# A change to a kernel

A Trainium2 kernel in raw Bass. Each change is traced through the code before it is run; then its result is given, and at the end why.

## The inputs

From the reference program:

~~~python
D_MODEL = 1024
BATCH = 1
SEQ = 512
DEPTH = 1
EPS = 1e-6
POOL_WINDOWS = (2, 4, 8, 16)
POOL_GROUPS = 4
POOL_WIDTH = D_MODEL // 2
POOL_GROUP_DIM = POOL_WIDTH // POOL_GROUPS
DN_HEADS = 8
DN_HEAD_DIM = 128
DN_WIDTH = DN_HEADS * DN_HEAD_DIM
CONV_WIDTH = 4
CHUNK = 64
PEER_HEADS = 8
N_KEYS = 128
N_EXPERTS = N_KEYS * N_KEYS
PEER_TOPK = 16
PEER_HALF = 128
PEER_QUERY_DIM = 2 * PEER_HALF
PEER_BLOCK = 64
SPLIT_POINTS = (
    POOL_WIDTH,
    POOL_WIDTH + 3 * DN_WIDTH,
    POOL_WIDTH + 4 * DN_WIDTH,
    POOL_WIDTH + 4 * DN_WIDTH + DN_HEADS,
    POOL_WIDTH + 4 * DN_WIDTH + 2 * DN_HEADS,
    POOL_WIDTH + 4 * DN_WIDTH + 2 * DN_HEADS + D_MODEL,
)
IN_COLS = POOL_WIDTH + 4 * DN_WIDTH + 2 * DN_HEADS + 2 * D_MODEL
HEAD_DIM = 64
NSA_HEADS = 8
NSA_KV_HEADS = 2
SWA_HEADS = 8
SWA_KV_HEADS = 2
CMP_BLOCK = 32
CMP_STRIDE = 16
CMP_HIDDEN = 256
SLC_BLOCK = 64
N_SELECT = 16
NSA_WINDOW = 512
SWA_WINDOW = 128
Q_BLOCK = 128
RMS_EPS = 1e-6
NEG = -1e30
def setup_inputs(seed=0):
    out = dict(first_inputs(seed))
    for name, value in second_inputs(seed + 1).items():
        if name != "x":
            out[name + "_2"] = value
    return out
def setup_inputs(seed=0):
    import zlib
    import numpy as np
    out = dict(_drawn_inputs(seed))
    spreads = {}
    factors = {'b_ada_2': 4.03, 'g_post_2': 2.67, 'pe_cmp_k_2': 64.0, 'pe_cmp_v_2': 8.0}
    for name, (base, spread) in spreads.items():
        noise = np.random.default_rng([zlib.crc32(name.encode()), seed]).standard_normal(out[name].shape)
        drawn = base * np.exp(spread * noise) if base else spread * noise
        out[name] = __import__('jax').numpy.asarray(drawn.astype(out[name].dtype))
    for name, factor in factors.items():
        out[name] = (out[name] * factor).astype(out[name].dtype)
    return out
~~~

## The kernel

This version passes the check below. Parts that the changes do not touch are left out, as marked.

~~~python
import numpy as np
import concourse.bass as bass
from concourse import mybir
from contextlib import ExitStack
D = 1024
S = 512
P = 128
KT = D // P
TT = S // P
HEADS = 8
HD = 128
TOPK = 16
RING = 8
EPS = 1e-6
EXPERTS_A = 128
# ... lines 16 to 40 left out
STREAM = {}
# ... lines 42 to 45 left out
    STREAM[_n] = _at
# ... lines 47 to 53 left out
def program(nc, x_in, stream, params_in, consts_in, keys_in, out):
# ... lines 55 to 58 left out
    hidden_dram = nc.dram_tensor("hidden", [EXPERTS_A, P, S], f32).ap()
    gate_dram = nc.dram_tensor("gate_matrix", [CD, P, EXPERTS_A, BLOCK_T], f32).ap()
    with ExitStack() as ctx:
# ... lines 62 to 70 left out
        ring = sb("ring", RING * 1024)[:, :].rearrange("p (s n) -> p s n", s=RING)
        RS = sb("rstd", S)
        small = sb("small", 1024)
        work_at = -(-nc.sbuf_base // 32) * 32
        work = sb("work", 31600)
        ps = ctx.enter_context(nc.psum_tensor("ps", [P, 8, 512], f32))
# ... lines 77 to 97 left out
        XT = view(acts, 0, KT, S)
        XN = view(acts, KT * S, KT, S)
# ... lines 100 to 107 left out
        w_mix, w_ffn, w_final, w_mid, w_sum, w_post = (sm.take(KT) for x in range(6))
# ... lines 109 to 138 left out
        PICK_AT = r2.at
        keys = r2.take(16, P)
        SC, SC2, CAND2 = r2.take(2, TT, P), r2.take(TT, P), r2.take(TT, 128)
        V1, I1 = r2.take(TT, 16, TOPK), r2.take(TT, 16, TOPK)
        BITS = r2.take(4, 512)
        assert r2.at == PICK_AT + 8192
        PICK = [nc.alloc_sbuf_tensor_at(f"pick_{z}", [P, TOPK * 512], mybir.dt.bfloat16, offset=work_at + 4 * (PICK_AT + 4096 * z))[:, :]
                .rearrange("p (j n) -> p j n", j=TOPK) for z in range(2)]
        CAND, I1F = r2.take(TT, 128), r2.take(TT, 16, TOPK)
        CAND_FLAT = CAND.rearrange("p c n -> p (c n)")
        TOP, POS, PF = r2.take(TT, 8, TOPK), r2.take(TT, 8, TOPK), r2.take(2, TT, 8, TOPK)
        GSUM = r2.take(TT, 8)
        IDENT_H = nc.alloc_sbuf_tensor_at("ident_half", [P, P], mybir.dt.bfloat16, offset=work_at + 4 * r2.at)[:, :]
# ... lines 152 to 155 left out
        def split_at(name, base, at, *dims):
            t = nc.alloc_sbuf_tensor_at(name, [P, int(np.prod(dims))], mybir.dt.float32r, offset=base + 4 * at)
            return view(t, 0, *dims)
        XH, XL = split_at("x_hi", work_at, 0, KT, S), split_at("x_lo", work_at, 4096, KT, S)
        DH, RING_LO = split_at("down_hi", work_at, 28672, 2, 1024), split_at("ring_lo", ring_at, 0, RING, 1024)
# ... lines 161 to 166 stand in the diff
        GG = view(work, 24576, 2, CD, GROUP, BLOCK_T)
        ROW, YTOK = view(work, 0, ROWS, 1024), view(work, ROWS * 1024, 1024)
        HID_L, W_L = view(work, ROWS * 1024 + 1024, P), view(work, ROWS * 1024 + 1024 + P, P)
# ... lines 170 to 176 left out
        X_LO = split_at("xn_lo", acts_at, KT * S, KT, S)
        W_NEXT1 = split_at("w_hi_1_next", work_at, 20 * S, 1024)
        X_HI1, W_HI1 = split_at("xn_hi_1", acts_at, 0, KT, S), split_at("w_hi_1", work_at, IN_HI, 2, 1024)
        BA_HI, BA_LO = split_at("ba_hi", work_at, IN_HI + 2048, KT * 16), split_at("ba_lo", work_at, IN_HI + 2176, KT * 16)
# ... lines 181 to 185 left out
        W_NEXT2 = split_at("w_hi_2_next", work_at, r5.at + KT * S + 2048, 1024)
# ... lines 187 to 198 left out
        w_loaded = [sem(f"w_loaded_{s}") for s in range(RING)]
        tile_done = sem("tile_done")
        bank_free = [sem(f"bank_free_{b}") for b in range(4)]
# ... lines 202 to 205 left out
        norm_sq, norm_acc, norm_sum, norm_part = sem("norm_sq"), sem("norm_acc"), sem("norm_sum"), sem("norm_part")
# ... lines 207 to 229 left out
        sc_done, sc_ready, topk_done, cand_ready = (sem(n) for n in (
            "sc_done", "sc_ready", "topk_done", "cand_ready"))
        cand_used, picked, ident_half = sem("cand_used"), sem("picked"), sem("ident_half_ready")
# ... lines 233 to 242 left out
        x_hi, x_lo, prod_done = (sem(n) for n in ("x_hi", "x_lo", "prod_done"))
# ... lines 244 to 252 left out
        tile_hi, tile_lo, ba_hi, ba_lo = sem("tile_hi"), sem("tile_lo"), sem("ba_hi"), sem("ba_lo")
# ... lines 254 to 282 left out
        DOWN0, UP0 = STREAM["experts"], STREAM["experts"] + EXPERTS_A
        def up_bank(d):
            return 7 - d
        def fill_seq(f):
            return STREAM["fill_0"] if f == 0 else STREAM["fill_1"] if f == 1 else STREAM["fill_2"] + f - 2
        def in2_seq(t):
            return STREAM["w_in_2"] + t if t < 25 else fill_seq(t - 25)
        def filled_in(u, places):
            return [4 + (3 * u + p) // KT for p in places if (3 * u + p) % KT == KT - 1]
        def nth(base, later):
# ... lines 293 to 301 stand in the diff
        X_IN, X_DELTA, X_MERGED, X_IN2, X_ATTN, X_MERGED2 = range(6)
        block = ctx.enter_context(nc.Block())
        @block.sync
        def _(sp):
            sp.wait_ge(x_part[3], 16)
            for s in range(RING):
                sp.dma_start(ring[:, s, :], stream[s, :, :]).then_inc(w_loaded[s], 16)
                if s == 2:
                    sp.dma_start(consts[:, 2 * P:], consts_in[:, 2 * P:]).then_inc(consts_loaded, 16)
            e0 = STREAM["experts"]
            na, nd = STREAM["ada"], STREAM["dn_up"]
            for a, b, at in ((RING, na, RING), (na, nd, na + 32), (nd, e0, na), (e0, e0 + RING, e0)):
                with sp.Fori(0, (b - a) // RING) as i:
                    for s in range(RING):
                        sp.wait_ge(tile_done, i * RING + (a - RING + s + 1))
                        sp.dma_start(ring[:, s, :], stream[ds(i * RING + (at + s), 1), :, :]
                                     .rearrange("o p n -> p (o n)")).then_inc(w_loaded[s], 16)
# ... lines 319 to 328 left out
            with sp.Fori(0, 15) as p:
                for s in range(RING):
                    sp.wait_ge(tile_done, p * RING + (DOWN0 + s + 1))
                    sp.dma_start(ring[:, s, :], stream[ds(p * 16 + (e0 + 16 + s - (4 if s < 4 else 0)), 1), :, :]
                                 .rearrange("o p n -> p (o n)")).then_inc(w_loaded[s], 16)
                    store_hidden(s, p)
            for s in range(RING):
                sp.wait_ge(tile_done, DOWN0 + 120 + s + 1)
                sp.dma_start(ring[:, s, :], stream[e0 + 8 + s + (0 if s < 4 else 4), :, :]).then_inc(w_loaded[s], 16)
# ... lines 338 to 345 left out
            with sp.Fori(0, 14) as p:
                for s in range(RING):
                    sp.wait_ge(tile_done, p * RING + (UP0 + s + 1))
                    sp.dma_start(ring[:, s, :], stream[ds(p * 16 + (e0 + 24 + s + (0 if s < 4 else 4)), 1), :, :]
                                 .rearrange("o p n -> p (o n)")).then_inc(w_loaded[s], 16)
# ... lines 351 to 353 left out
            for s in range(RING):
                sp.wait_ge(tile_done, UP0 + 112 + s + 1)
                sp.dma_start(ring[:, s, :], stream[e0 + 248 + s, :, :]).then_inc(w_loaded[s], 16)
# ... lines 357 to 366 left out
            for n in range(STREAM["w_in_2"], N_STREAM):
# ... lines 368 to 375 left out
                sp.dma_start(ring[:, n % RING, :], stream[dram_of(n), :, :]).then_inc(w_loaded[n % RING], 16)
# ... lines 377 to 380 left out
            for k in range(KT):
# ... lines 382 to 385 left out
                sp.dma_start(out[:, k * S:(k + 1) * S], XT[:, k, :]).then_inc(out_written, 16)
            sp.wait_ge(out_written, 16 * KT)
        @block.gpsimd
        def _(pool):
# ... lines 390 to 398 left out
            for g in range(4):
                pool.wait_ge(bank_free[g], 1)
# ... lines 401 to 452 left out
            for d in range(KT):
                pool.wait_ge(bank_free[d % 4], (60 + d) // 4 + 1)
                g_.tensor_tensor(XN[:, d, :], GT[:, d, :], GT[:, 8 + d, :], ALU.add).then_inc(merged, 1)
            add_squares(SQ1, norm_sq, SQ_FFN, norm_acc)
# ... lines 457 to 463 stand in the diff
                g_.tensor_tensor(CAND[:, :, 64:112].rearrange("p c (a b) -> p c a b", a=12),
                                 over(a[:, :, 4:16], 3, 4), over(b[:, :, 0:4], 2, 12), ALU.add).then_inc(cand_ready, 1)
            with pool.Fori(0, ND // 16) as j:
# ... lines 467 to 499 left out
            for m in range(108, 113):
                pool.wait_ge(bank_free[m % 4], m // 4 + 1)
# ... lines 502 to 516 left out
            for d in range(KT):
                pool.wait_ge(bank_free[(121 + d) % 4], (121 + d) // 4 + 1)
                g_.tensor_tensor(XN[:, d, :], GT2[:, d, :], GT2[:, 8 + d, :], ALU.add).then_inc(merged, 1)
            add_squares(SQ1, norm_sq, SQ_POST, norm_acc)
            pool.wait_ge(final_part, KT)
            for k in range(1, KT, 2):
                pool.wait_ge(post_mul, k + 1)
                g_.tensor_tensor(XT[:, k, :], XT[:, k, :], ZZ[:, k, :], ALU.add).then_inc(out_odd, 1)
            pool.wait_ge(dup_done, 64)
        @block.scalar
        def _(act):
# ... lines 528 to 534 left out
            def tile_high(n0, t, dst, i=None, own=None):
                n, later = n0 + t, 0 if i is None else i
                act.wait_ge(w_loaded[n % RING], later * 16 + 16 * (n // RING + 1))
                if t >= 2 and own is None:
                    act.wait_ge(tile_done, later * 8 + (n - 1))
                nc.scalar.activation(dst[:, t % 2, :] if own is None else own, ring[:, n % RING, :], ACT.Copy)\
                    .then_inc(tile_hi, 1)
            def x_high(k, src, dst):
                nc.scalar.activation(dst[:, k, :], src[:, k, :], ACT.Copy).then_inc(xn_hi, 1)
# ... lines 544 to 597 left out
            for u in range(16):
# ... lines 599 to 601 left out
                take(36 + u, GT[:, u, :], ACT.Sigmoid).then_inc(bank_free[u % 4], 1)
# ... lines 603 to 623 left out
            for r in range(HEADS // 2):
# ... lines 625 to 639 left out
                def ktok(p, h, s, b):
                    act.wait_ge(dT[p].sem, dT[p].done(r, "turn"))
                    nc.scalar.activation(four(s.kt), ps[:, b, :], ACT.Copy).then_inc(dA[p].sem, 1)
# ... lines 643 to 649 left out
                def lts(p, h, s, b):
                    act.wait_ge(dT[p].sem, dT[p].done(r, "lt"))
                    nc.scalar.activation(four(s.df), ps[:, b + 2, :], ACT.Copy).then_inc(dA[p].sem, 1)
# ... lines 653 to 658 left out
                for l in range(1, LEVELS):
                    def x(p, h, s, b):
                        act.wait_ge(dT[p].sem, dT[p].done(r, f"x{l}"))
                        nc.scalar.activation(four(s.x), ps[:, b, :], ACT.Copy).then_inc(dA[p].sem, 1)
                    each(x)
                for c in range(TT):
                    def vn(p, h, s, b):
                        act.wait_ge(dT[p].sem, dT[p].done(r, f"v{c}"))
                        nc.scalar.activation(s.vn, ps[:, b + 1, 0:P], ACT.Copy).then_inc(dA[p].sem, 1)
# ... lines 668 to 684 left out
            act.dma_start(view(acts, 0, KT * S), x_in).then_inc(x_loaded, 16)
            act.wait_ge(tile_done, nd)
            for p0 in ADA_PART:
# ... lines 688 to 693 stand in the diff
                    tile_high(nd, t + 2, W_HID)
                if t == KT - 1:
                    tile_high(nd, t + 3, W_HID, None, W_NEXTD)
                if t < KT:
                    act.wait_ge(merged, t + 1)
                    x_high(t, XN, M_HI1)
                else:
# ... lines 701 to 706 stand in the diff
                act.wait_ge(norm_part, KT + k + 1)
# ... lines 708 to 715 stand in the diff
                    act.wait_ge(tile_done, STREAM["query"] + hz + 1)
# ... lines 717 to 722 stand in the diff
                    if q >= 2:
# ... lines 724 to 731 stand in the diff
            def gelu(a, i=None, stride=16):
                act.wait_ge(tile_done, nth((DOWN0 + a + 1, stride), i))
                if a >= 2:
                    act.wait_ge(hidden_stored[a % 2], nth((16 * (a // 2), 8 * stride), i))
                nc.scalar.activation(GE[:, a % 2, :], ps[:, a % 2, :], ACT.Gelu).then_inc(gelu_done, 1)
            def high_up(b, i=None):
                act.wait_ge(w_loaded[b % RING], nth((16 * ((UP0 + b) // RING + 1), 16), i))
                if b >= 4:
                    act.wait_ge(tile_done, nth((UP0 + b - 3, 8), i))
                nc.scalar.activation(UH[:, b % 4, :], ring[:, b % RING, :], ACT.Copy).then_inc(up_hi, 1)
# ... lines 742 to 764 stand in the diff
                            nc.scalar.activation(GB[:, par, :, t:t + 4],
                                                 ps[:, 4 + t // 4 % 4, :].rearrange("p (t i) -> p i t", t=4), ACT.Copy)\
                                .then_inc(gate_out, 1)
# ... lines 768 to 775 stand in the diff
                act.wait_ge(gate_written[par], 16 * (CD // 2) + 16)
            for a in range(120, 128):
                if a + 2 < EXPERTS_A:
                    high_down(a + 2)
                gelu(a)
# ... lines 781 to 786 left out
            with act.Fori(0, 14) as i:
# ... lines 788 to 793 left out
            n0 = STREAM["w_in_2"]
            nc.scalar.activation(zero_exp[:, 3:4], eps_norm, ACT.Sqrt)
            act.wait_ge(weights_ready, 2)
            for d in range(KT):
                act.wait_ge(acc_done, 8 + d + 1)
                nc.scalar.activation(XN[:, d, :], XT[:, d, :], ACT.Square, scale=w_sum[:, d:d + 1]).then_inc(norm_sq, 1)
# ... lines 800 to 805 left out
            for k in range(KT):
                act.wait_ge(norm_part, 2 * KT + k + 1)
                nc.scalar.activation(X_HI2[:, k, :], XN[:, k, :], ACT.Identity, bias=mod[:, k:k + 1]).then_inc(xn_hi, 1)
            def fill_high(t):
                n, prev = in2_seq(t), in2_seq(t - 2)
                act.wait_ge(w_loaded[n % RING], 16 * (n // RING + 1))
                act.wait_ge(tile_done, prev + 1)
                nc.scalar.activation(W_HI2[:, t % 2, :], ring[:, n % RING, :], ACT.Copy).then_inc(tile_hi, 1)
            for u in range(21):
# ... lines 815 to 822 left out
                take(92 + u, dst, ACT.Silu if 8 <= u < 16 else ACT.Copy).then_inc(bank_free[u % 4], 1)
            for t in range(23, 27):
                fill_high(t)
            def fill_take(f):
# ... lines 827 to 829 left out
                nc.scalar.activation(FG[:, f % 2, :], ps[:, 3, :], ACT.Copy).then_inc(fill_free, 1)
                if f + 2 < 16:
                    fill_high(25 + f + 2)
            act.wait_ge(tile_done, STREAM["v_tok"] + 4)
# ... lines 834 to 837 left out
            for kv in range(2):
                act.wait_ge(tile_done, STREAM["cmp_k1" if kv == 0 else "cmp_v1"] + 4)
# ... lines 840 to 925 left out
        def _(dve):
# ... lines 927 to 937 left out
            def scaled(k, src, dst, weight, bank=SUM_BANK):
                return v.scalar_tensor_tensor(dst[:, k, :], src[:, k, :], weight[:, k:k + 1], ps[:, bank, :],
                                              ALU.mult, ALU.mult)
# ... lines 941 to 1019 left out
            for r in range(HEADS // 2):
# ... lines 1021 to 1059 left out
                def level0(p, h, s, b):
                    dve.wait_ge(dA[p].sem, dA[p].done(r, "lts"))
                    link(v.tensor_tensor(s.tt, s.df, over(const("block")[:, 0:P], 1, TT), ALU.mult))
                    v.tensor_tensor(s.tt, over(ident, 1, TT), s.tt, ALU.subtract).then_inc(dV[p].sem, 1)
# ... lines 1064 to 1119 left out
            for d in range(KT):
                dve.wait_ge(tile_done, nd + d + 1)
                v.tensor_tensor(GT[:, 8 + d, :], GT[:, 8 + d, :], ps[:, d % 4, :], ALU.mult)\
                    .then_inc(bank_free[d % 4], 1)
# ... lines 1124 to 1127 left out
                x_low(X_MERGED, d, XN, M_HI1, X_LO)
# ... lines 1129 to 1131 left out
            last.then_inc(ada_read, 1)
            dve.wait_ge(ada_read, 1)
            link(v.scalar_tensor_tensor(g_eff, mod[:, 8:16], 1.0, param("g_pre"), ALU.add, ALU.mult))
# ... lines 1135 to 1190 stand in the diff
            flat = posu.rearrange("p c h k -> p (c h k)")
            bits = [BITS[:, x, :].bitcast(u32) for x in range(4)]
            for dst, op, n in zip(bits, (ALU.logical_shift_right,) * 2 + (ALU.bitwise_and,) * 2, (4, 2, 12, 3)):
# ... lines 1194 to 1196 left out
            link(v.scalar_tensor_tensor(first, bits[1], 12.0, bits[0], ALU.subtract, ALU.max))
            link(v.scalar_tensor_tensor(second, first, 4.0, bits[2], ALU.is_lt, ALU.mult))
            link(v.tensor_tensor(second, second, bits[3], ALU.add))
            dve.wait_ge(sc_done, 16)
# ... lines 1201 to 1207 stand in the diff
                for j in range(TOPK):
# ... lines 1209 to 1222 stand in the diff
            link(last)
            v.tensor_copy(TILE_Q, SEL_L[:, 0, :])
            v.tensor_scalar(LOOK_T, SEL_L[:, 0, :], float(EXPERTS_A - GROUP), -float(GROUP), ALU.is_ge, ALU.mult)
            link(v.tensor_tensor(TILE_L, ident, iota, ALU.mult))
            link(v.tensor_reduce(COL_L, TILE_L, AX.X, ALU.add))
            link(v.tensor_scalar(TILE_Q, TILE_Q, 2, None, ALU.logical_shift_right))
            link(v.tensor_tensor(LOOK_T, LOOK_T, SEL_L[:, 0, :], ALU.add))
# ... lines 1230 to 1240 stand in the diff
                for x in range(16):
                    for u in (0, 4):
                        t, slot = 8 * x + u, 8 * (x % 2) + u
                        dve.wait_ge(token_mm, i * 128 + (t + 4))
# ... lines 1245 to 1253 stand in the diff
                if b % GROUP == 0:
                    dve.wait_ge(hidden_loaded[g % 2], nth((16 * (g // 2 + 1), 16), i))
                    dve.wait_ge(gate_loaded[g % 2], nth((16 * (g // 2 + 1), 16), i))
                h = HD_IN[:, g % 2, b % GROUP, :].rearrange("p (c t) -> p c t", t=BLOCK_T)
                v.tensor_tensor(h, h, GG[:, g % 2, :, b % GROUP, :], ALU.mult).then_inc(prod_done, 1)
            def low_up(b, i=None):
                dve.wait_ge(up_hi, nth((b + 1, 8), i))
                v.tensor_tensor(UL[:, b % 4, :], ring[:, b % RING, :], UH[:, b % 4, :].bitcast(f32), ALU.subtract)\
                    .then_inc(up_lo, 1)
            def low_act(b, i=None):
                dve.wait_ge(w_hi, nth((b + 1, 8), i))
                v.tensor_tensor(WL[:, b % 4, :], HD_IN[:, b // GROUP % 2, b % GROUP, :], WH[:, b % 4, :].bitcast(f32),
                                ALU.subtract).then_inc(w_done, 1)
# ... lines 1267 to 1300 left out
            for d in range(KT):
                dve.wait_ge(y_done, d + 1)
                v.tensor_tensor(XT[:, d, :], XT[:, d, :], ps[:, up_bank(d), :], ALU.add).then_inc(acc_done, 1)
# ... lines 1304 to 1317 left out
            for k in range(KT + 1):
                if k < KT:
                    scaled(k, XT, XN, w_mid).then_inc(norm_part, 1)
                if k:
                    dve.wait_ge(xn_hi, 8 * X_IN2 + k)
                    v.scalar_tensor_tensor(X_LO[:, k - 1, :], XN[:, k - 1, :], mod[:, k - 1:k],
                                           X_HI2[:, k - 1, :].bitcast(f32), ALU.add, ALU.subtract).then_inc(xn_lo, 1)
            def fill_low(t):
                n = in2_seq(t)
                dve.wait_ge(tile_hi, SPLIT_BEFORE[n0] + t + 1)
                v.tensor_tensor(RING_LO[:, n % RING, :], ring[:, n % RING, :], W_HI2[:, t % 2, :].bitcast(f32),
                                ALU.subtract).then_inc(tile_lo, 1)
            for t in range(3, 25):
# ... lines 1331 to 1333 left out
                if 7 <= t < 7 + KT:
                    dve.wait_ge(norm_bc, SUM_FINAL)
                    scaled(t - 7, XT, XT, w_final, FINAL_BANK).then_inc(final_part, 1)
# ... lines 1337 to 1451 left out
        def _(pe):
            def mm(o, lhsT, rhs, start=True, stop=True):
                return nc.tensor.matmul(o, lhsT, rhs, start=start, stop=stop, skip_group_check=True)
            def weights(n):
                pe.wait_ge(w_loaded[n % RING], 16 * (n // RING + 1))
                return ring[:, n % RING, :]
            def project(n, m, x):
                w = weights(n)
                pe.wait_ge(bank_free[m % 4], m // 4)
                for k in range(KT):
                    last = mm(ps[:, m % 4, :], w[:, k * P:(k + 1) * P], x[:, k, :], k == 0, k == KT - 1)
                last.then_inc(tile_done, 1)
            def three(o, wh, wl, xh, xl, first, last):
                mm(o, wh, xh, first, False)
                mm(o, wh, xl, False, False)
                return mm(o, wl, xh, False, last)
            def project_split(n0, t, m, j, wh, x, i=None, odd=0, own=None):
# ... lines 1469 to 1472 left out
                for k in range(KT):
                    if i is None:
                        pe.wait_ge(xn_lo, 8 * j + k + 1)
                    ks = slice(k * P, (k + 1) * P)
# ... lines 1477 to 1487 left out
            def project_half_split(n0, t, m, k0):
                s = (n0 + t) % RING
                pe.wait_ge(tile_lo, SPLIT_BEFORE[n0] + t + 1)
                for o in range(2):
                    pe.wait_ge(bank_free[(m + o) % 4], (m + o) // 4)
                    for k in range(4):
                        pe.wait_ge(xn_lo, 8 * X_ATTN + k0 + k + 1)
                        ks = slice(o * 512 + k * P, o * 512 + (k + 1) * P)
# ... lines 1496 to 1498 left out
            def project_pair(n0, t, m, j, hi, x, order=range(KT), odd=0):
                for k in order:
                    pe.wait_ge(xn_lo, 8 * j + k + 1)
                    ks = slice(k * P, (k + 1) * P)
# ... lines 1503 to 1543 left out
            for c in range(TT):
                cs = slice(c * P, (c + 1) * P)
                for k in range(KT):
                    ks = slice(k * 16, (k + 1) * 16)
# ... lines 1548 to 1566 left out
            for r in range(HEADS // 2):
# ... lines 1568 to 1575 left out
                def spread(p, h, s, b):
                    pe.wait_ge(dV[p].sem, dV[p].done(r, "rd"))
                    mm(ps[:, b, :], ones, s.sq[:, 0, :])
                    mm(ps[:, b + 1, :], ones, s.sq[:, 1, :]).then_inc(dT[p].sem, 1)
# ... lines 1580 to 1595 left out
                def decay(p, h, s, b):
                    pe.wait_ge(dV[p].sem, dV[p].done(r, "gu"))
                    pe.wait_ge(dA[p].sem, dA[p].done(r, "ktok"))
                    mm(ps[:, b, :], ones, s.gu.rearrange("p c t -> p (c t)")).then_inc(dT[p].sem, 1)
# ... lines 1600 to 1629 left out
                for c in range(TT):
                    def pq(p, h, s, b):
                        pe.wait_ge(dV[p].sem, dV[p].done(r, f"o{c - 1}"))
                        mm(ps[:, b, 0:P], QKV[:, 8 + h, c * P:(c + 1) * P], s.state)
                        mm(ps[:, b, P:2 * P], QKV[:, h, c * P:(c + 1) * P], s.state).then_inc(dT[p].sem, 1)
                    def vnew(p, h, s, b):
                        pe.wait_ge(dV[p].sem, dV[p].done(r, f"r{c}" if c else f"u{LEVELS - 1}"))
                        mm(ps[:, b + 1, 0:P], s.tt[:, c, :], s.r if c else s.vb[:, 0, :]).then_inc(dT[p].sem, 1)
# ... lines 1638 to 1651 left out
            project_pair(STREAM["dn_up"], 0, 60, X_DELTA, W_HID, (Z_HI, Z_LO))
            for u in range(2, 8):
                if u == 3:
                    pe.wait_ge(ada_rows, 1)
                project_split(STREAM["dn_up"], u, 60 + u, X_DELTA, W_HID, (Z_HI, Z_LO), own=W_NEXTD if u == 2 else None)
            for t in range(24):
                p0 = ADA_PART[t // 8]
                last = mm(ps[:, ADA_BANK[t // 8], t:t + 1], ADA_ROWS[p0:p0 + 1, (t % 8) * P:(t % 8 + 1) * P], ones[p0:p0 + 1, 0:1])
            last.then_inc(ada_turned, 1)
            project_pair(STREAM["dn_up"], 8, 68, X_MERGED, W_HID, (M_HI1, X_LO))
            for u in range(10, 16):
                project_split(STREAM["dn_up"], u, 60 + u, X_MERGED, W_HID, (M_HI1, X_LO), own=W_NEXTD if u == 10 else None)
            sum_squares(SQ1, norm_acc, 2, norm_sq, SQ_FFN)
            spread_rstd(SUM_FFN)
# ... lines 1666 to 1682 stand in the diff
                    pe.wait_ge(sc_ready, q - 3)
                for c in range(TT):
                    last = mm(ps[:, 4 + q % 4, c * P:(c + 1) * P], QP[:, q % 4, c * P:(c + 1) * P], keys[:, q, :])
                last.then_inc(sc_done, 1)
            for b in range(2):
                pe.wait_ge(bank_free[b], 23)
            def hidden(a, i=None, stride=16):
                pe.wait_ge(down_lo, nth((a + 1, stride), i))
                if a >= 2:
                    pe.wait_ge(gelu_done, nth((a - 1, stride), i))
                for k in range(KT):
                    ks = slice(k * P, (k + 1) * P)
                    last = three(ps[:, a % 2, :], DH[:, a % 2, ks], RING_LO[:, a % RING, ks], XH[:, k, :], XL[:, k, :],
                                 k == 0, k == KT - 1)
                last.then_inc(tile_done, 1)
            def gate_tokens(x, i):
                for u in range(8):
                    t, slot = 8 * x + u, 8 * (x % 2) + u
                    if u % 4 == 0:
                        pe.wait_ge(gate_out, i * 32 + (t // 4 + 1))
                        pe.wait_ge(gated_a, i * 32 + (t // 4 + 1))
# ... lines 1704 to 1711 stand in the diff
            for z, bank in ((0, 4), (1, 5)):
                for j in range(TOPK):
                    pe.wait_ge(picked, z * TOPK + j + 1)
                    for c in range(TD):
# ... lines 1716 to 1735 stand in the diff
            def expert_part(b, d):
                dd = slice(d * P, (d + 1) * P)
                return three(ps[:, up_bank(d), 0:ND], UH[:, b % 4, dd], UL[:, b % 4, dd], WH[:, b % 4, :], WL[:, b % 4, :],
                             b == 0, b == EXPERTS_A - 1)
            def expert_ready(b, i=None):
                pe.wait_ge(up_lo, nth((b + 1, 8), i))
                pe.wait_ge(w_done, nth((b + 1, 8), i))
# ... lines 1743 to 1752 left out
            with pe.Fori(0, 14) as i:
# ... lines 1754 to 1780 left out
            def fill(n):
                for x in range(filled[0], filled[0] + n):
                    f, k = divmod(x, KT)
                    t, s = 25 + f, fill_seq(f) % RING
                    if k == 0:
                        pe.wait_ge(tile_lo, SPLIT_BEFORE[n0] + t + 1)
                        if f:
                            pe.wait_ge(fill_free, f)
                        else:
                            pe.wait_ge(bank_free[3], 28)
                    ks = slice(k * P, (k + 1) * P)
# ... lines 1792 to 1797 left out
            for j in range(4):
                t, n = 21 + j, STREAM["v_tok"] + j
                pe.wait_ge(tile_lo, SPLIT_BEFORE[n0] + t + 1)
                for c in range(TT):
                    cs = slice(c * P, (c + 1) * P)
# ... lines 1803 to 1821 left out
            for b in range(4):
                pe.wait_ge(bank_free[b], (113 - b + 3) // 4)
# ... lines 1824 to 1995 left out
~~~

## The check

Each version is built for the chip and then run in the instruction-level simulator with its race detector on. The run must end, and the outputs must be finite and agree with the reference within bounds. A version can fail by a data race, a semaphore race, a deadlock, NaN or inf, wrong values, a read of memory that it has not written, or a refusal by the build. The simulator fills memory that was never written with NaN and refuses most reads of bytes that still belong to an earlier tile. The race detector takes semaphore waits and drains, with what follows from them, as order. Queue order serves between TensorE's matmuls and transposes, except in the row-tile case below; on another engine it does not order a compute instruction's write after an earlier compute instruction's read, whatever the distance. It also counts as data races, when nothing orders them, two engines on one PSUM bank and 32-partition quadrant, reads included; two matmuls from different row tiles of one tiling mode into one bank and quadrant; and two Pool instructions in which different Q7 cores both read or both write the same 16 partitions, the cores being counted from each operand's start partition. A wait on an engine's compute instruction covers its earlier compute instructions. Most reads of SBUF or PSUM bytes last written under another tensor's name are refused, padding included.

## Change 1, to the kernel above

~~~diff
--- before.py
+++ after.py
@@ -161,6 +161,7 @@
         r3 = Region(work, 8192)
         ONE_A, ONE_B = r3.take(16, P), r3.take(16, P)
         GB = r3.take(2, EXPERTS_A, BLOCK_T)
+        W_NEXTQ = split_at("w_hi_q_next", work_at, PICK_AT + 6144, 1024)
         UH, UL = split_at("up_hi", work_at, 8192, 4, 1024), split_at("up_lo", work_at, 12288, 4, 1024)
         WH, WL = split_at("act_hi", work_at, 16384, 4, ND), split_at("act_lo", work_at, 16384 + 4 * ND, 4, ND)
         HD_IN = view(work, 20480, 2, GROUP, ND)
@@ -293,9 +294,13 @@
             return base[0] if later is None else later * base[1] + base[0]
         def pair_side(v, level, side):
             return v.rearrange("p (a s n) -> p a s n", s=2, n=2 ** level)[:, :, side, :]
-        IN_TILES, DN_TILES, IN2_TILES, OUT_TILES = 52, 16, 41, 16
-        SPLIT_BEFORE = {STREAM["w_in"]: 0, STREAM["dn_up"]: IN_TILES, STREAM["w_in_2"]: IN_TILES + DN_TILES,
-                        STREAM["o_nsa"]: IN_TILES + DN_TILES + IN2_TILES}
+        IN_TILES, DN_TILES, Q_TILES, IN2_TILES, OUT_TILES = 52, 16, 16, 41, 16
+        SPLIT_BEFORE = {STREAM["w_in"]: 0, STREAM["dn_up"]: IN_TILES, STREAM["query"]: IN_TILES + DN_TILES,
+                        STREAM["w_in_2"]: IN_TILES + DN_TILES + Q_TILES,
+                        STREAM["o_nsa"]: IN_TILES + DN_TILES + Q_TILES + IN2_TILES}
+        TOKEN_TILE = 24
+        def query_tile(t):
+            return W_NEXTQ if t == 2 else DH[:, t % 2, :]
         SUM_BANK, FINAL_BANK = 7, 6
         SQ_MIX, SQ_FFN, SQ_MID, SQ_POST = (KT * x for x in range(4))
         SUM_MIX, SUM_FFN, SUM_MID, SUM_FINAL, SUM_POST = range(1, 6)
@@ -457,7 +462,7 @@
             for h in range(8):
                 pool.wait_ge(topk_done, 2 * h + 2)
                 if h:
-                    pool.wait_ge(cand_used, h)
+                    pool.wait_ge(cand_used, 2 * h)
                 a, b = V1[:, :, 2 * h, :], V1[:, :, 2 * h + 1, :]
                 g_.tensor_tensor(CAND[:, :, 0:64].rearrange("p c (a b) -> p c a b", a=4),
                                  over(a[:, :, 0:4], 3, 16), over(b, 2, 4), ALU.add)
@@ -688,6 +693,13 @@
                 last = nc.scalar.activation(ADA_ROWS[p0:p0 + 1, :].rearrange("p (b n) -> p b n", b=2),
                                             ps[p0:p0 + 1, 3:8:4, :], ACT.Copy)
             last.then_inc(ada_rows, 1)
+            nq = STREAM["query"]
+            def query_high(t):
+                n = nq + t
+                act.wait_ge(w_loaded[n % RING], 16 * (n // RING + 1))
+                if t >= 3:
+                    act.wait_ge(tile_done, n - 1)
+                nc.scalar.activation(query_tile(t), ring[:, n % RING, :], ACT.Copy).then_inc(tile_hi, 1)
             for t in range(DN_TILES):
                 act.wait_ge(tile_done, nd + t + 1)
                 if t + 2 < DN_TILES and t not in (0, KT):
@@ -701,6 +713,8 @@
                     d = t - KT
                     act.wait_ge(bank_free[d % 4], (68 + d) // 4 + 1)
                     square(d, XT, SQ1, norm_sq)
+                for q in {13: (0,), 14: (1, 2)}.get(t, ()):
+                    query_high(q)
             act.dma_start(keys.rearrange("p a b -> p (a b)"), keys_in).then_inc(keys_loaded, 16)
             root(SUM_FFN, SUM_BANK, eps_norm)
             for k in range(KT):
@@ -708,8 +722,7 @@
                 nc.scalar.activation(XH[:, k, :], XN[:, k, :], ACT.Copy).then_inc(x_hi, 1)
             def high_down(a, i=None, stride=16):
                 act.wait_ge(w_loaded[a % RING], nth((16 * ((DOWN0 + a) // RING + 1), 2 * stride), i))
-                if a >= 2:
-                    act.wait_ge(tile_done, nth((DOWN0 + a - 1, stride), i))
+                act.wait_ge(tile_done, nth((DOWN0 + a - 1, stride), i))
                 nc.scalar.activation(DH[:, a % 2, :], ring[:, a % RING, :], ACT.Copy).then_inc(down_hi, 1)
             for hz in range(17):
                 if hz < 16:
@@ -717,6 +730,10 @@
                     if hz >= 4:
                         act.wait_ge(sc_done, hz - 3)
                     take(76 + hz, QP[:, hz % 4, :], ACT.Copy).then_inc(bank_free[hz % 4], 1)
+                    if 1 <= hz < 14:
+                        query_high(hz + 2)
+                    elif hz >= 14:
+                        high_down(hz - 14)
                 if hz:
                     q = hz - 1
                     act.wait_ge(sc_done, q + 1)
@@ -724,8 +741,6 @@
                         act.wait_ge(topk_done, q - 1)
                     nc.scalar.activation(SC[:, q % 2, :, :].rearrange("p c t -> p (c t)"), ps[:, 4 + q % 4, :],
                                          ACT.Copy).then_inc(sc_ready, 1)
-                    if q in (12, 13):
-                        high_down(q - 12)
             nc.scalar.activation(zero_exp[:, 0:1], ea[:, 0:1], ACT.Copy).then_inc(gate_out, 4)
             nc.scalar.activation(zero_exp[:, 1:2], ea[:, 0:1], ACT.Copy).then_inc(gate_written[0], 16)
             nc.scalar.activation(zero_exp[:, 2:3], ea[:, 0:1], ACT.Copy).then_inc(gate_written[1], 16)
@@ -742,23 +757,23 @@
             def high_act(b, i=None):
                 act.wait_ge(prod_done, nth((b + 1, 8), i))
                 nc.scalar.activation(WH[:, b % 4, :], HD_IN[:, b // GROUP % 2, b % GROUP, :], ACT.Copy).then_inc(w_hi, 1)
-            for a in range(16):
+            for a in range(TOKEN_TILE):
                 high_down(a + 2)
                 gelu(a)
-                if a == 3:
+                if a == 12:
                     act.wait_ge(gd_ready, 1)
                     nc.scalar.activation(TOP.rearrange("p c h k -> p (c h k)"), view(CAND_FLAT, 0, 512), ACT.Exp)\
                         .then_inc(ge_ready, 1)
                 for n, dst in enumerate((I1T, I2T, GTT)):
-                    if a == (9, 9, 10)[n]:
+                    if a == (17, 17, 18)[n]:
                         act.wait_ge(turned, n + 1)
                         nc.scalar.activation(dst, ps[:, 4 + n, 0:ND], ACT.Copy).then_inc(turned_read, 1)
             with act.Fori(0, 3) as i:
                 for par in range(2):
                     act.wait_ge(gate_written[par], i * 16 + 16)
                     for x in range(8):
-                        high_down(16 + 8 * par + x + 2, i)
-                        gelu(16 + 8 * par + x, i)
+                        high_down(TOKEN_TILE + 8 * par + x + 2, i)
+                        gelu(TOKEN_TILE + 8 * par + x, i)
                         for u in (0, 4):
                             t = 8 * x + u
                             act.wait_ge(token_mm, i * 128 + (par * 64 + t + 4 + 16))
@@ -768,8 +783,8 @@
                     act.wait_ge(gate_out, i * 32 + (16 * (par + 1) + 4))
                     act.dma_start(gate_dram[ds(i * 2 + par, 1), :, :, :].rearrange("o p i t -> p (o i t)"),
                                   GB[:, par, :, :].rearrange("p i t -> p (i t)")).then_inc(gate_written[par], 16)
-            with act.Fori(0, 7) as i:
-                for a in range(64, 72):
+            with act.Fori(0, 6) as i:
+                for a in range(TOKEN_TILE + 48, TOKEN_TILE + 56):
                     high_down(a + 2, i, 8)
                     gelu(a, i, 8)
             for par in range(2):
@@ -1135,56 +1150,70 @@
             v.tensor_tensor(w_mid, w_final, g_eff, ALU.mult)
             v.scalar_tensor_tensor(w_post, param("g_post"), float(np.sqrt(D)), mod[:, 16:24], ALU.mult, ALU.mult)
             dve.wait_ge(x_loaded, 16)
+            nq = STREAM["query"]
+            def query_low(t):
+                n = nq + t
+                dve.wait_ge(tile_hi, SPLIT_BEFORE[nq] + t + 1)
+                v.tensor_tensor(RING_LO[:, n % RING, :], ring[:, n % RING, :], query_tile(t).bitcast(f32),
+                                ALU.subtract).then_inc(tile_lo, 1)
             for d in range(KT):
                 if d and d + 10 < DN_TILES:
                     tile_low(nd, d + 10, W_HID)
                 dve.wait_ge(tile_done, STREAM["mix_out"] + d + 1)
                 v.tensor_tensor(XT[:, d, :], XT[:, d, :], ps[:, d % 4, :], ALU.add).then_inc(bank_free[d % 4], 1)
+                for q in {5: (0,), 6: (1, 2)}.get(d, ()):
+                    query_low(q)
             for b in range(4):
                 dve.wait_ge(bank_free[b], 19)
             rstd(SUM_FFN)
             dve.wait_ge(norm_bc, SUM_FFN)
-            for k in range(KT):
-                scaled(k, XT, XN, w_ffn).then_inc(norm_part, 1)
-            for k in range(KT):
-                dve.wait_ge(x_hi, k + 1)
-                v.tensor_tensor(XL[:, k, :], XN[:, k, :], XH[:, k, :].bitcast(f32), ALU.subtract).then_inc(x_lo, 1)
+            for k in range(KT + 1):
+                if k < KT:
+                    scaled(k, XT, XN, w_ffn).then_inc(norm_part, 1)
+                if k:
+                    dve.wait_ge(x_hi, k)
+                    v.tensor_tensor(XL[:, k - 1, :], XN[:, k - 1, :], XH[:, k - 1, :].bitcast(f32), ALU.subtract)\
+                        .then_inc(x_lo, 1)
             def low_down(a, i=None, stride=16):
                 dve.wait_ge(down_hi, nth((a + 1, stride), i))
                 v.tensor_tensor(RING_LO[:, a % RING, :], ring[:, a % RING, :], DH[:, a % 2, :].bitcast(f32), ALU.subtract)\
                     .then_inc(down_lo, 1)
             i1u, posu = I1.bitcast(u32), POS.bitcast(u32)
             def top16(sources, spare, values, indices, sig):
-                for c in range(TT):
+                for c in range(len(sources)):
                     last = v.max(values[c][:, 0:8], sources[c])
                 link(last)
-                for c in range(TT):
+                for c in range(len(sources)):
                     v.max_index(indices[c][:, 0:8], values[c][:, 0:8], sources[c])
-                for c in range(TT):
+                for c in range(len(sources)):
                     last = v.match_replace(spare[c], values[c][:, 0:8], sources[c], -3.0e38)
                 link(last)
-                for c in range(TT):
+                for c in range(len(sources)):
                     last = v.max(values[c][:, 8:16], spare[c])
                 link(last)
-                for c in range(TT):
+                for c in range(len(sources)):
                     last = v.max_index(indices[c][:, 8:16], values[c][:, 8:16], spare[c])
                 last.then_inc(sig, 1)
-            def pick(h):
-                dve.wait_ge(cand_ready, h + 1)
-                top16([CAND[:, c, 0:112] for c in range(TT)], [CAND2[:, c, 0:112] for c in range(TT)],
-                      [TOP[:, c, h, :] for c in range(TT)], [posu[:, c, h, :] for c in range(TT)], cand_used)
+            def half_pick(n):
+                h, cs = n // 2, range(2) if n % 2 == 0 else range(2, TT)
+                if n % 2 == 0:
+                    dve.wait_ge(cand_ready, h + 1)
+                top16([CAND[:, c, 0:112] for c in cs], [CAND2[:, c, 0:112] for c in cs],
+                      [TOP[:, c, h, :] for c in cs], [posu[:, c, h, :] for c in cs], cand_used)
             for q in range(16):
+                if q < 13:
+                    query_low(q + 3)
+                elif q < 15:
+                    low_down(q - 13)
                 dve.wait_ge(sc_ready, q + 1)
                 top16([SC[:, q % 2, c, :] for c in range(TT)], [SC2[:, c, :] for c in range(TT)],
                       [V1[:, c, q, :] for c in range(TT)], [i1u[:, c, q, :] for c in range(TT)], topk_done)
-                if q % 2 == 0 and q:
-                    pick(q // 2 - 1)
-                if q in (12, 13, 14):
-                    low_down(q - 12)
-            low_down(3)
-            pick(7)
-            low_down(4)
-            dve.wait_ge(cand_used, 8)
+            low_down(2)
+            for n in range(16):
+                half_pick(n)
+                if n % 3:
+                    low_down(3 + n // 3 * 2 + n % 3 - 1)
+            dve.wait_ge(cand_used, 16)
             dve.wait_ge(topk_done, 16)
             v.tensor_copy(IDENT_H, ident).then_inc(ident_half, 1)
             link(v.tensor_copy(I1F, i1u))
@@ -1201,7 +1230,7 @@
             gtmp = view(CAND_FLAT, 0, TT, 8, TOPK)
             v.tensor_tensor(gtmp, TOP, TOP[:, :, :, 0:1].broadcast_to([P, TT, 8, TOPK]), ALU.subtract)\
                 .then_inc(gd_ready, 1)
-            low_down(5)
+            low_down(13)
             for z in range(2):
                 rank = PF[:, z, :, :, :].rearrange("p c h k -> p (c h) k")
                 idx = I1F.rearrange("p c (h z) j -> p (c h) z j", z=2)[:, :, z, :]
@@ -1209,14 +1238,14 @@
                     v.scalar_tensor_tensor(PICK[z][:, j, :].rearrange("p (n k) -> p n k", k=TOPK), rank, float(j),
                                            over(idx[:, :, j], 2, TOPK), ALU.is_equal, ALU.mult).then_inc(picked, 1)
                     if j % 8 == 7:
-                        low_down(6 + 2 * z + j // 8)
+                        low_down(14 + 2 * z + j // 8)
             dve.wait_ge(ge_ready, 1)
             link(v.tensor_reduce(GSUM, TOP, AX.X, ALU.add))
             link(v.reciprocal(GSUM, GSUM))
             v.tensor_tensor(TOP, TOP, over(GSUM, 3, TOPK), ALU.mult).then_inc(gate_ready, 1)
             dve.wait_ge(gate_ready, 1)
             v.tensor_copy(GATE_L, TOP[:, TD, :, :].rearrange("p h k -> p (h k)"))
-            low_down(10)
+            low_down(18)
             dve.wait_ge(picked, 2 * TOPK)
             for z in range(2):
                 last = v.tensor_reduce(SEL_L[:, z, :], PICK[z][:, :, ND:S].rearrange("p j n -> p n j"), AX.X, ALU.add)
@@ -1230,11 +1259,11 @@
             link(v.scalar_tensor_tensor(TILE_L, TILE_Q, float(GROUP), LOOK_T, ALU.mult, ALU.add))
             link(v.scalar_tensor_tensor(LOOK_T, TILE_L, float(P), SEL_L[:, 1, :], ALU.mult, ALU.add))
             v.tensor_scalar(ROW_IDX, LOOK_T, float((STREAM["experts"] + 8) * P), None, ALU.add)
-            low_down(11)
+            low_down(19)
             link(v.scalar_tensor_tensor(TILE_L, SEL_L[:, 0, :], float(P), SEL_L[:, 1, :], ALU.mult, ALU.add))
             link(v.tensor_scalar(LOOK_T, TILE_L, float(S), float(ND), ALU.mult, ALU.add))
             v.tensor_scalar(HID_IDX, LOOK_T, COL_L, None, ALU.add).then_inc(index_ready, 1)
-            for a in range(12, 18):
+            for a in range(20, 26):
                 low_down(a)
             dve.wait_ge(turned_read, 3)
             with dve.Fori(0, 3) as i:
@@ -1245,9 +1274,9 @@
                         for one, key, ready in ((ONE_A, I1T, onehot_a), (ONE_B, I2T, onehot_b)):
                             v.tensor_tensor(one[:, slot:slot + 4, :], over(iota, 1, 4), over(key[:, ds(i * 128 + t, 4)], 2, P),
                                             ALU.is_equal).then_inc(ready, 1)
-                    low_down(16 + x + 2, i)
-            with dve.Fori(0, 7) as i:
-                for a in range(64, 72):
+                    low_down(TOKEN_TILE + x + 2, i)
+            with dve.Fori(0, 6) as i:
+                for a in range(TOKEN_TILE + 48, TOKEN_TILE + 56):
                     low_down(a + 2, i, 8)
             def product(b, i=None):
                 g = b // GROUP
@@ -1666,17 +1695,27 @@
             pe.wait_ge(ada_read, 1)
             for b in range(2):
                 pe.wait_ge(bank_free[b], 19)
+            nq = STREAM["query"]
             for k in range(KT):
-                pe.wait_ge(norm_part, KT + k + 1)
+                pe.wait_ge(x_lo, k + 1)
+                ks = slice(k * P, (k + 1) * P)
                 for o in range(2):
-                    w = weights(STREAM["query"] + o) if k == 0 else ring[:, (STREAM["query"] + o) % RING, :]
-                    last = mm(ps[:, o, :], w[:, k * P:(k + 1) * P], XN[:, k, :], k == 0, k == KT - 1)
+                    if k == 0:
+                        pe.wait_ge(tile_lo, SPLIT_BEFORE[nq] + o + 1)
+                    last = three(ps[:, o, :], query_tile(o)[:, ks], RING_LO[:, (nq + o) % RING, ks], XH[:, k, :], XL[:, k, :],
+                                 k == 0, k == KT - 1)
                     if k == KT - 1:
                         last.then_inc(tile_done, 1)
             pe.wait_ge(keys_loaded, 16)
             for hz in range(1, 17):
                 if 1 < hz < 16:
-                    project(STREAM["query"] + hz, 76 + hz, XN)
+                    pe.wait_ge(tile_lo, SPLIT_BEFORE[nq] + hz + 1)
+                    pe.wait_ge(bank_free[hz % 4], (76 + hz) // 4)
+                    for k in range(KT):
+                        ks = slice(k * P, (k + 1) * P)
+                        last = three(ps[:, hz % 4, :], query_tile(hz)[:, ks], RING_LO[:, (nq + hz) % RING, ks], XH[:, k, :],
+                                     XL[:, k, :], k == 0, k == KT - 1)
+                    last.then_inc(tile_done, 1)
                 q = hz - 1
                 pe.wait_ge(bank_free[(76 + q) % 4], (76 + q) // 4 + 1)
                 if q >= 4:
@@ -1704,8 +1743,7 @@
                         pe.wait_ge(onehot_b, i * 32 + (t // 4 + 1))
                     mm(ps[:, 4 + t // 4 % 4, (t % 4) * P:(t % 4 + 1) * P], ONE_B[:, slot, :], ONE_A[:, slot, :])\
                         .then_inc(token_mm, 1)
-            pe.wait_ge(x_lo, KT)
-            for a in range(9):
+            for a in range(17):
                 hidden(a)
             pe.wait_ge(sc_ready, 16)
             pe.wait_ge(ident_half, 1)
@@ -1716,20 +1754,20 @@
                         last = mm(ps[:, bank, c * P:(c + 1) * P], PICK[z][:, j, c * P:(c + 1) * P], IDENT_H,
                                   j == 0 and c == 0, j == TOPK - 1)
                 last.then_inc(turned, 1)
-            hidden(9)
+            hidden(17)
             pe.wait_ge(gate_ready, 1)
             for c in range(TD):
                 last = nc.tensor.transpose(ps[:, 6, c * P:(c + 1) * P], TOP[:, c, :, :].rearrange("p h k -> p (h k)"), ident)
             last.then_inc(turned, 1)
-            for a in range(10, 16):
+            for a in range(18, TOKEN_TILE):
                 hidden(a)
             pe.wait_ge(turned_read, 3)
             with pe.Fori(0, 3) as i:
                 for x in range(16):
-                    hidden(16 + x, i)
+                    hidden(TOKEN_TILE + x, i)
                     gate_tokens(x, i)
-            with pe.Fori(0, 7) as i:
-                for a in range(64, 72):
+            with pe.Fori(0, 6) as i:
+                for a in range(TOKEN_TILE + 48, TOKEN_TILE + 56):
                     hidden(a, i, 8)
             for a in range(120, 128):
                 hidden(a)
~~~

### Trace

1. The hunks in order.
- New view `W_NEXTQ`: f32r, 1024 words at `PICK_AT + 6144`.
- `SPLIT_BEFORE` gains 16 query tiles, shifting the tile_hi/tile_lo bases of later streams. `TOKEN_TILE = 24` and `query_tile` are new.
- Pool waits `cand_used` at `2 * h`.
- ACT `query_high` fills DH or W_NEXTQ and increments tile_hi. Tiles 0 to 2 are split in the DN loop, 3 to 15 in the hz loop.
- `high_down` always waits on tile_done; `high_down(0)` and `(1)` move to hz 14 and 15.
- ACT hidden loops: 24 leading tiles, 48 in token loops, 6 trips of 8. The Exp moves to a=12, the turned copies to 17, 17, 18.
- DVE `query_low` writes RING_LO. The XN and XL loops are fused, picks become half picks, and `low_down` is renumbered.
- PE: query becomes a three-product split on banks 0 to 3, and hidden tiles are renumbered.

2. What does `W_NEXTQ` overlay? From `PICK_AT`: keys take 2048 words, SC/SC2/CAND2 take 1024+512+512, and V1/I1 take 1024 each, giving 6144. BITS follows to 8192, as the assertion confirms. W_NEXTQ therefore covers BITS rows 0 and 1, and lies inside PICK[1]. ACT writes it under its own name; DVE `query_low(2)` and PE tile 2 read it under that name. DVE writes BITS only after `dve.wait_ge(topk_done, 16)`. That follows sc_ready 16, which follows sc_done 16, issued by PE after tile 2. The reuse is ordered. The keys DMA touches only offsets 0 to 2047, disjoint. What occupied these words and DH's words before DN t=13 depends on omitted declarations, so no finding rests there.

3. Do tile_hi and tile_lo stay in tile order? Of the ACT DN trips, t=13 runs `tile_high(15)` and then `query_high(0)`; t=14 adds 1 and 2. On DVE, d=5 runs `tile_low(15)` before `query_low(0)`, and d=6 runs 1 and 2. The query base is 52+16=68, so tile 0 waits for 69 and tile 2 for 71. The hz loop adds 3 to 15, ending at 84, the new `w_in_2` base. The order and totals agree.

4. Can the early query work deadlock? At t=13 ACT waits bank_free[1] >= (68+5)//4+1 = 19, supplied by DVE's add at d=5, before `query_low(0)`. At t=14 it waits bank_free[2] >= 19, supplied at d=6 before `query_low(1)`. ACT t=15 waits on d=7, which follows query lows whose highs are already issued at t=14. The ring loads for nq..nq+2 need tile_done up to nd+11, already passed. No cycle.

5. Are RING_LO and DH reused safely? Query tile 0 reuses the low slot of nd+8; DVE has waited tile_done nd+14. Tiles 1 and 2 reuse slots of nd+9 and nd+10, also done. For t=3, `tile_done >= n - 1` means nq+2, so tile 1, the previous DH[1] user, is finished. At t=4 the threshold nq+3 covers tile 0; at t=15 it is nq+14, covering tile 13. PE waits tile_lo before each tile, so tile_done also covers DVE's earlier read of DH. Slot t%8 in RING_LO was last used by tile t-8, older still. Closed by that wait.

6. Does the hz loop interlock? At hz=1 ACT has tile 1 done and splits tile 3. DVE q=0 runs `query_low(3)` before waiting sc_ready 1. ACT then waits sc_done 1, which PE gives after tile 1 and does not need tile 3. At hz=8 ACT splits 10; the previous trip waited topk_done for q=6, threshold 5, supplied by DVE q=4. DVE q=7 then lowers 10. At hz=13 tile 15 is split. At hz=14 `high_down(0)` waits tile_done DOWN0-1 = nq+15, just met; at hz=15 `high_down(1)` waits DOWN0, also met. DVE lowers these at q=13 and q=14. No wait points forward.

7. Is XH/XL ready for the query? DVE scales XN[k], ACT waits norm_part KT+k+1 and writes XH[k], and DVE's next trip subtracts after x_hi. PE waits `x_lo, k + 1` for all eight slices before later tiles reuse them. Bank 7, read by `scaled`, is rewritten by scores only at q=3, after x_lo 8. PE banks 0 to 3 wait `(76 + hz) // 4`; for hz=4 that is 20, met by hz=0's take. Operands have the same forms as `hidden`. The missing low-by-low product is small and finite; the other split projections use the same sum.

8. Do half picks race on CAND or CAND2? Half 2h covers c 0 and 1, half 2h+1 covers c 2 and 3. Pool rewriting CAND for h waits 2h counts, thus both halves of h-1. For h=7 it waits 14; DVE's cand_ready for h=7 is 8. In each half, `match_replace` writes CAND2 after `link(last)`. The body of `link` is not printed; its use before dependent reads shows it as the DVE ordering point. The Trainium skill's VectorE page says DRAIN alone does not make same-engine read-after-write safe, so this point matters; each dependent stage still follows a link. Final cand_used is 16.

9. Is every low tile issued once? q gives 0 and 1, then 2. Half picks n=1,2,4,5,7,8,10,11,13,14 give 3 through 12. Next is 13, then 14,15,16,17 in the pick loops, then 18, 19, and 20 to 25. Token loops give 26 to 73, and six trips from 74 give 74 to 121. ACT has 2 to 25, the same 26 to 73 and 74 to 121. PE runs 0 to 16, 17, 18 to 23, 24 to 71, 72 to 119, then 120 to 127. Strides 16 and 8 preserve ring slot and DH parity.

10. Do the Exp and turned waits cycle? ACT at a=12 has finished `high_down(14)` and `gelu(12)`, and waits gd_ready; DVE supplies it after low 12 and before low 13. PE's hidden(16) uses low 16, issued at z=1, j=15? That indexing needs correction: j=7 gives `14 + 2*1 + 0 = 16`, and j=15 gives 17. Both precede ge_ready's wait, and ge_ready comes from ACT a=12, so all picks complete. ACT a=17 needs hidden(17) and turned 2; PE supplies turned 1 and 2 before hidden(17). At a=18, `high_down(20)` needs hidden(18), whose low follows gate_ready; PE issues the third transpose before it. DVE reaches low 25 through ACT a=23, then turned_read 3. No cycle. PE waits sc_ready 16 before taking banks 4 to 6, so the score reads have ended.

11. The forecast is a pass. The riskiest new access is W_NEXTQ with DH being filled during DN; its later reuse is closed by topk_done 16 and tile_done n-1. The remaining doubt is earlier ownership of those bytes in unprinted layout lines.

Verdict before the run: it passes the check (chance of passing: 77 in 100).

### Result

The version passed the check. It also gave the right result on a Trainium2 chip.

## Why change 1 passed

A near version failed with a data race:

~~~text
RaceCondition: Single-core race (core 0)
READ(ring) without proper synchronization with prior op WRITE(ring_lo_55) which is DVE instruction #585, but this READ is only synchronized with DVE instructions through #584.
Prior Instruction I-6662 : DVE TensorTensor wait:S[tile_hi]>=67 out=[dt.float32r@ring_lo_55_set+6144:[[8192, 128], [1, 1024]]] in=[dt.float32@ring_set+6144:[[8192, 128], [1, 1024]], dt.float32@w_hi_d_73_set:[[2048, 128], [1, 1024]]] op=AluOpType.subtract  update:S[tile_lo]++1
[cut]
~~~

From that version to this one:

~~~diff
--- before.py
+++ after.py
@@ -714,6 +714,6 @@
                     act.wait_ge(bank_free[d % 4], (68 + d) // 4 + 1)
                     square(d, XT, SQ1, norm_sq)
-                if t in (11, 12, 13):
-                    query_high(t - 11)
+                for q in {13: (0,), 14: (1, 2)}.get(t, ()):
+                    query_high(q)
             act.dma_start(keys.rearrange("p a b -> p (a b)"), keys_in).then_inc(keys_loaded, 16)
             root(SUM_FFN, SUM_BANK, eps_norm)
@@ -1162,6 +1162,6 @@
                 dve.wait_ge(tile_done, STREAM["mix_out"] + d + 1)
                 v.tensor_tensor(XT[:, d, :], XT[:, d, :], ps[:, d % 4, :], ALU.add).then_inc(bank_free[d % 4], 1)
-                if d in (4, 5, 6):
-                    query_low(d - 4)
+                for q in {5: (0,), 6: (1, 2)}.get(d, ()):
+                    query_low(q)
             for b in range(4):
                 dve.wait_ge(bank_free[b], 19)
~~~

The delicate place is the shared count of `tile_hi`. `tile_low(nd, 14)` waits for SPLIT_BEFORE 52 + 14 + 1 = 67 and then overwrites the ring slot with its low part: `RING_LO` is placed at `ring_at`, and the printed DVE instruction's own read and write both start at offset 6144, slot 6. The wait is right only if ACT's increments come in tile order.

The near version ran `query_high(0)` at t=11, after `tile_high(13)`. Tile 13 brought the count to 66 and query 0 to 67, before `tile_high(14)` at t=12. The DVE write could then pass while ACT still had to read tile 14 from the ring. The message's wait of 67, `w_hi_d` operand and slot 6 are exactly that write. The reader's instruction is cut; it is likely ACT's `tile_high(14)`.

Here `{13: (0,), 14: (1, 2)}` puts query 0 after `tile_high(15)`, so count 67 means tile 14 again. The DVE table `{5: (0,), 6: (1, 2)}` does the same for `tile_lo`: the near version's `query_low(0)` at d=4 preceded `tile_low(15)`, so PE's wait for tile 15 could pass early (not run).

The deciding rule comes from the code's count arithmetic, with the message confirming it.

The trace in hindsight. The forecast was right. Step 3 decided it: it put `tile_high(15)` before `query_high(0)`, and `tile_low(15)` before `query_low(0)`, and its counts 68, 69, 71 and 84 recount correctly. Step 10 corrects its own question about j=15 inside the step; low 16 is issued at z=1, j=7.

Step 11 named the `W_NEXTQ` and `DH` bytes as riskiest, whereas the near version broke on the order step 3 had closed. No step says that `RING_LO` overwrites the ring, the fact on which the reported race turns. Steps 2 and 11 left earlier ownership of those bytes to unprinted lines, and step 8 inferred `link`; the pass settles both for this build in the simulator.

To carry over. When new work increments a semaphore whose waits are computed from tile numbers, list all its increments in issue order and check that none comes before an older tile's. Do this first where the waiter overwrites what the incrementing engine reads, as the in-place low split does here.
